# A change to a kernel

A Trainium2 kernel in raw Bass. Each change is traced through the code before it is run; then its result is given, and at the end why.

## The inputs

From the reference program:

~~~python
D_MODEL = 1024
BATCH = 1
SEQ = 256
DEPTH = 2
HEAD_DIM = 64
BLOCK = 128
ROPE_THETA = 10000.0
EPS = 1e-6
NEG = -1e30
N_BRANCH = 3
BRANCH_WIDTH = D_MODEL // 4
SB_HEADS = BRANCH_WIDTH // HEAD_DIM
MLA_HEADS = 4
MLA_V = BRANCH_WIDTH // MLA_HEADS
MLA_NOPE = 64
MLA_ROPE = 32
MLA_Q_LORA = D_MODEL // 4
MLA_KV_LORA = D_MODEL // 8
DIL_CONFIGS = ((128, 1), (512, 4), (2048, 16))
DIL_HEADS = BRANCH_WIDTH // HEAD_DIM
SB_COLS = 3 * SB_HEADS * HEAD_DIM
MLA_COLS = MLA_Q_LORA + MLA_KV_LORA + MLA_ROPE
DIL_COLS = len(DIL_CONFIGS) * 3 * DIL_HEADS * HEAD_DIM
GATE_COLS = N_BRANCH * D_MODEL
IN_COLS = SB_COLS + MLA_COLS + DIL_COLS + GATE_COLS
N_GROUPS = 4
EXPERTS_PER_GROUP = 4
N_EXPERTS = N_GROUPS * EXPERTS_PER_GROUP
TOP_K = 2
D_EXPERT = D_MODEL // 4
kernel_name = "hybrid_sb_mla_dilated_hmoe"
_drawn_inputs = setup_inputs
def setup_inputs(seed: int = 0) -> dict:
    key = jax.random.key(seed)
    ks = jax.random.split(key, 24)
    f32 = jnp.float32
    def nrm(k, shape, fan_in):
        return jax.random.normal(k, shape, f32) * (fan_in ** -0.5)
    def gain(k, shape):
        return 1.0 + 0.02 * jax.random.normal(k, shape, f32)
    x = jax.random.normal(ks[0], (BATCH, SEQ, D_MODEL), f32)
    offset = jax.random.randint(ks[1], (BATCH, 1), 0, 4096, dtype=jnp.int32)
    positions = offset + jnp.arange(SEQ, dtype=jnp.int32)[None, :]
    return {
        "x": x,
        "positions": positions,
        "g_mix": gain(ks[2], (DEPTH, D_MODEL)),
        "w_in": nrm(ks[3], (DEPTH, D_MODEL, IN_COLS), D_MODEL),
        "g_q_lat": gain(ks[4], (DEPTH, MLA_Q_LORA)),
        "w_uq": nrm(ks[5], (DEPTH, MLA_Q_LORA, MLA_HEADS * (MLA_NOPE + MLA_ROPE)), MLA_Q_LORA),
        "g_kv_lat": gain(ks[6], (DEPTH, MLA_KV_LORA)),
        "w_ukv": nrm(ks[7], (DEPTH, MLA_KV_LORA, MLA_HEADS * (MLA_NOPE + MLA_V)), MLA_KV_LORA),
        "w_branch": nrm(ks[8], (DEPTH, N_BRANCH, BRANCH_WIDTH, D_MODEL), BRANCH_WIDTH),
        "w_out": nrm(ks[9], (DEPTH, D_MODEL, D_MODEL), D_MODEL),
        "g_ffn": gain(ks[10], (DEPTH, D_MODEL)),
        "w_group_router": nrm(ks[11], (DEPTH, D_MODEL, N_GROUPS), D_MODEL),
        "b_group_router": 0.01 * jax.random.normal(ks[12], (DEPTH, N_GROUPS), f32),
        "w_expert_router": nrm(ks[13], (DEPTH, D_MODEL, N_EXPERTS), D_MODEL),
        "b_expert_router": 0.01 * jax.random.normal(ks[14], (DEPTH, N_EXPERTS), f32),
        "w_gate": nrm(ks[15], (DEPTH, N_EXPERTS, D_MODEL, D_EXPERT), D_MODEL),
        "w_up": nrm(ks[16], (DEPTH, N_EXPERTS, D_MODEL, D_EXPERT), D_MODEL),
        "w_down": nrm(ks[17], (DEPTH, N_EXPERTS, D_EXPERT, D_MODEL), D_EXPERT),
        "g_final": gain(ks[18], (D_MODEL,)),
    }
def setup_inputs(seed=0):
    import zlib
    import numpy as np
    out = dict(_drawn_inputs(seed))
    spreads = {}
    factors = {'g_q_lat': 8.0,
     'g_kv_lat': 6.711,
     'b_group_router': 3.814,
     'b_expert_router': 4.615,
     'g_final': 2.904}
    for name, (base, spread) in spreads.items():
        noise = np.random.default_rng([zlib.crc32(name.encode()), seed]).standard_normal(out[name].shape)
        drawn = base * np.exp(spread * noise) if base else spread * noise
        out[name] = __import__('jax').numpy.asarray(drawn.astype(out[name].dtype))
    for name, factor in factors.items():
        out[name] = (out[name] * factor).astype(out[name].dtype)
    return out
~~~

## The kernel

This version passes the check below. Parts that the changes do not touch are left out, as marked.

~~~python
import numpy as np
D_MODEL = 1024
SEQ = 256
DEPTH = 2
HEAD = 64
THETA = 10000.0
EPS = 1e-6
NEG = -1e30
P = 128
TILES = SEQ // P
CHUNKS = D_MODEL // P
BRANCHES = 3
WIDTH = D_MODEL // 4
HEADS = WIDTH // HEAD
NOPE, ROPE = 64, 32
MLA_QK = NOPE + ROPE
# ... lines 17 to 20 left out
RAW_SLOTS = 4
SPLIT_SLOTS = 3
# ... lines 23 to 27 left out
MIX_UNITS = len(MIX)
# ... lines 29 to 31 left out
GROUP_UNITS = len(MOE_SPLIT)
MOE_UNITS = GROUPS * GROUP_UNITS
MOE_SLOTS = SPLIT_SLOTS + 1
DOWN_SLOTS = PER_GROUP
assert MIX_UNITS % RAW_SLOTS == MIX_UNITS % SPLIT_SLOTS == 0
# ... lines 37 to 47 stand in the diff
PJ += [(f"moe_norm{c}", "dve") for c in range(4)] + [("logits", "dve"), ("rank", "dve")]
PJ_INDEX = {name: i for i, (name, _) in enumerate(PJ)}
PJ_BANKS = 3
# ... lines 51 to 62 stand in the diff
    _at += _n
CONST_COLS = _at
FRONT_COLS = CONST["before"][0]
# ... lines 66 to 70 left out
def build(nc, x, positions, mix_weights, moe_weights, params, g_final, constants, out):
# ... lines 72 to 77 left out
    def place(name, shape, dtype=F32, at=None):
        size = 4 * int(np.prod(shape[1:]))
        if at is None:
            at = cursor[0]
            cursor[0] += (size + 31) // 32 * 32
        return nc.alloc_sbuf_tensor_at(name, shape, dtype, offset=at), at
# ... lines 84 to 92 left out
    hTf, hTf_at = place("hTf", [P, CHUNKS, SEQ])
# ... lines 94 to 112 left out
    rope = {k: tables[:, i, :] for i, k in enumerate(("sin64", "sin96", "cos64", "cos96"))}
# ... lines 114 to 125 left out
    dq, dk, dv = ([place(f"d{g}{c}", [P, 2, SEQ])[0] for g in range(3)] for c in "qkv")
    mq, _ = place("mq", [P, HEADS, SEQ])
    mk, _ = place("mk", [P, HEADS, SEQ])
# ... lines 129 to 131 left out
    sbq, sbq_at = place("sbq", [P, 2, SEQ])
    sbk, _ = place("sbk", [P, 2, SEQ])
    sbv, _ = place("sbv", [P, TILES, WIDTH])
# ... lines 135 to 142 stand in the diff
    full_turns, _ = place("full_turns", [P, 4, SEQ], F32, dil_at + 6144)
    end_mix = cursor[0]
# ... lines 145 to 173 left out
    def const(name, rows=P):
        a, b = CONST[name]
        return cst[0:rows, a:b]
# ... lines 177 to 182 left out
    with ctx:
        ps = ctx.enter_context(nc.psum_tensor("ps", [P, 8, 512], F32))
        def sem(name):
            return ctx.enter_context(nc.semaphore(name))
        OV = ps[:, 3, :]
# ... lines 188 to 193 left out
        def alone(eng, sem_, value):
            eng.wait_ge(sem_, value)
            eng.sem_inc(waits_carried, 1)
        def two(ap):
            return ap.rearrange("p (b n) -> p b n", b=2)
        def pj(name):
            return ps[:, PJ_INDEX[name] % PJ_BANKS, :]
# ... lines 201 to 208 left out
        pj_full, pj_act, pj_dve = sem("pj_full"), sem("pj_act"), sem("pj_dve")
# ... lines 210 to 212 left out
        angles_ready, tables_ready = sem("angles_ready"), sem("tables_ready")
# ... lines 214 to 219 left out
        lat_sq_ready, lat_full, lat_var, lat_rstd = (sem("lat_sq_ready"), sem("lat_full"),
                                                     sem("lat_var"), sem("lat_rstd"))
        norm_diag_ready, stat_cleared = sem("norm_diag_ready"), sem("stat_cleared")
# ... lines 223 to 228 stand in the diff
        tr_full, pT_ready = sem("tr_full"), sem("pT_ready")
        av_done = sem("av_done")
# ... lines 231 to 252 left out
        def pj_emptied(name):
            i = PJ_INDEX[name]
            who = PJ[i][1]
            return who, sum(w == who for _, w in PJ[:i + 1])
# ... lines 257 to 262 stand in the diff
            w = 128 * (b + 1)
            return [(b, g * w, w, g) for g in range(3)]
        @block.sync
        def _(sp):
            def load(n, slot, src, width):
                sp.wait_ge(split_lo, n + 1)
                sp.dma_start(raw[:, slot, 0:width], src).then_inc(weights_landed[slot], 16)
            def load_down(e, src, q=None):
# ... lines 271 to 276 left out
                sp.dma_start(w_down[:, e, :], src).then_inc(down_landed[e], 16)
# ... lines 278 to 287 left out
            with sp.Fori(0, DEPTH) as layer:
                alone(sp, routed, layer + 1)
                before = sp.value_load(rounds[0:1, 0:1], min_val=0, max_val=2 * DEPTH)
# ... lines 291 to 315 left out
        def _(act):
            def split(u, width=UNIT, hi=None):
                slot = u % RAW_SLOTS
                hi = w_hi[:, u % SPLIT_SLOTS, :] if hi is None else hi
                act.wait_ge(weights_landed[slot], 16 * (landed + u // RAW_SLOTS + 1))
                act.activation(hi[:, 0:width], raw[:, slot, 0:width], ACT.Copy).then_inc(split_hi, 1)
            act.dma_start(cst[:, 0:FRONT_COLS], constants[:, 0:FRONT_COLS]).then_inc(front_landed, 16)
            act.dma_start(pos_i[:, :], positions.broadcast_to([P, SEQ])).then_inc(pos_landed, 16)
# ... lines 324 to 339 left out
            act.dma_start(gfin[:, :], g_final.broadcast_to([P, D_MODEL])).then_inc(gfin_landed, 16)
            with act.Fori(0, DEPTH) as layer:
                alone(act, routed, layer + 1)
                before = act.value_load(rounds[0:1, 0:1], min_val=0, max_val=2 * DEPTH)
                landed = act.snap(layer * (MIX_UNITS // RAW_SLOTS) + before * (MOE_UNITS // RAW_SLOTS))
                def full(name):
                    act.wait_ge(pj_full, layer * len(PJ) + PJ_INDEX[name] + 1)
# ... lines 347 to 354 left out
                def copy(name, dst, src=None):
                    full(name)
                    act.activation(dst, pj(name) if src is None else src, ACT.Copy).then_inc(pj_act, 1)
                with act.If(1 - layer):
                    split(0)
                for c in range(4):
                    act.wait_ge(pj_dve, layer * PJ_TOTAL["dve"] + c + 1)
                    act.activation(hT_hi[:, 2 * c:2 * c + 2, :], hTf[:, 2 * c:2 * c + 2, :],
                                   ACT.Copy).then_inc(hT_hi_ready, 1)
# ... lines 364 to 369 stand in the diff
                copy("sbk", sbk[:, :, :])
                after(2)
                full("cq")
                act.activation(lat_sq[:, 0:2, :], pj("cq"), ACT.Square)
# ... lines 374 to 376 left out
                act.activation(two(sb_a[:, 1024:1536]), TR2, ACT.Abs, scale=HEAD ** -0.5).then_inc(act_chain, 1)
                after(3)
                act.activation(lat_sq[:, 2, :], pj("ckv")[:, 0:SEQ], ACT.Square).then_inc(lat_sq_ready, 1)
# ... lines 380 to 387 left out
                with act.If(1 - layer):
                    act.wait_ge(front_landed, 16)
                    act.wait_ge(const_landed, 16)
                    for name in ("ident", "before", "ones"):
                        act.activation(exact(name), const(name), ACT.Copy)
                    act.wait_ge(angles_ready, 1)
# ... lines 394 to 423 stand in the diff
                    rows = ((0, 128), (128, 384)) if kind == "mla" else ((0, 384 * (b + 1)),)
                    for i, (lo, hi) in enumerate(rows):
                        ins = act.activation(probs[:, j % 2, lo:hi], probs[:, j % 2, lo:hi], ACT.Exp,
# ... lines 427 to 429 left out
                def out_of_transposes(j):
# ... lines 431 to 433 left out
                    if j == 0:
                        act.wait_ge(roped, (layer + 1) * len(ROTATIONS))
                    elif j == HEADS:
                        act.wait_ge(ov_full, layer * BRANCHES + 2)
                    elif j >= 1:
                        act.wait_ge(av_done, layer * (len(JOBS) - 2) + j - (j > HEADS))
                    act.activation(pT[:, 0:n, :], TR[:, 0:128 * n], ACT.Copy).then_inc(pT_ready, 1)
                exps(0)
                for i in range(12):
# ... lines 443 to 446 left out
                    act.activation(gates[:, i // 4, 2 * (i % 4):2 * (i % 4) + 2, :], pj(f"gate{i}"), ACT.Tanh,
                                   scale=0.5).then_inc(pj_act, 1)
# ... lines 449 to 473 left out
                def ahead(q, v):
                    n = v + SPLIT_SLOTS
                    landed = act.snap((layer + 1) * (MIX_UNITS // RAW_SLOTS) + q * (GROUP_UNITS // RAW_SLOTS))
                    act.wait_ge(weights_landed[n % RAW_SLOTS], 16 * (landed + n // RAW_SLOTS + 1))
# ... lines 478 to 542 left out
        def _(pool):
            def rsqrt(out_, in_, exponent):
                return pool.tensor_tensor(out_, in_, exponent, ALU.pow)
            def norm_rstd(n):
                alone(pool, squares_ready, TILES * (n + 1))
                pool.tensor_scalar(stat[:, 2:4], stat[:, 0:2], 1.0 / D_MODEL, EPS, ALU.mult,
                                   ALU.add).then_inc(pool_chain, 1)
                pool.wait_ge(pool_chain, n + 1)
                rsqrt(stat[:, 4:6], stat[:, 2:4], const("minus_half")[:, 0:2]).then_inc(rstd_ready, 1)
# ... lines 552 to 554 left out
                ins.then_inc(angles_chain, 1)
                pool.wait_ge(angles_chain, angle_steps[0])
            pool.wait_ge(front_landed, 16)
# ... lines 558 to 564 stand in the diff
            for half, lead in ((slice(0, 2), 0.0), (slice(2, 4), 0.25)):
                ins = pool.tensor_scalar(turns[:, half, :], tables[:, half, :], 1.0 / two_pi, lead, ALU.mult, ALU.add)
            step(ins)
            step(pool.tensor_scalar(turns[:, :, :], turns[:, :, :], 12582912.0, None, ALU.add))
# ... lines 569 to 571 left out
            for part in parts:
                step(pool.tensor_scalar(full_turns[:, :, :], turns[:, :, :], part, None, ALU.mult))
                step(pool.tensor_tensor(tables[:, :, :], tables[:, :, :], full_turns[:, :, :], ALU.subtract))
            step(pool.tensor_scalar(tables[:, 2:4, :], tables[:, 2:4, :], 0.25 * two_pi, None, ALU.add))
            pool.tensor_scalar(tables[:, :, :], tables[:, :, :], 3.1415925, -3.1415925, ALU.min,
                               ALU.max).then_inc(angles_ready, 1)
# ... lines 578 to 608 stand in the diff
                    pool.tensor_tensor(m, m, gates[:, 1, 2 * j:2 * j + 2, :], ALU.add).then_inc(pair_merged, 1)
                norm_rstd(layer * 2 + 1)
                def low_downs(r):
# ... lines 612 to 625 left out
        def _(dve):
# ... lines 627 to 636 left out
            def split(n, u, width=UNIT, slots=None):
                dve.wait_ge(split_hi, n + 1)
                hi, lo = slots or (w_hi[:, u % SPLIT_SLOTS, :], w_lo[:, u % SPLIT_SLOTS, :])
                dve.tensor_tensor(lo[:, 0:width], raw[:, u % RAW_SLOTS, 0:width],
                                  hi[:, 0:width].bitcast(F32), ALU.subtract).then_inc(split_lo, 1)
# ... lines 642 to 652 left out
            with dve.Fori(0, DEPTH) as layer:
                steps["layer"] = 0
                alone(dve, routed, layer + 1)
                before = dve.value_load(rounds[0:1, 0:1], min_val=0, max_val=2 * DEPTH)
# ... lines 657 to 660 left out
                def full(name):
                    dve.wait_ge(pj_full, layer * len(PJ) + PJ_INDEX[name] + 1)
                def after(u):
                    split(first + u + SPLIT_SLOTS, u + SPLIT_SLOTS, slot_width(u + SPLIT_SLOTS))
                def scaled_transposes(prefix, gain, c):
                    full(f"{prefix}{c}")
                    g = param(gain)[:, 2 * c:2 * c + 2].unsqueeze(2).broadcast_to([P, 2, SEQ])
# ... lines 668 to 683 stand in the diff
                ins.then_inc(norm_diag_ready, 1)
                chain(dve.tensor_copy(par[:, :], all_params[:, layer, :]))
# ... lines 686 to 727 left out
                dve.tensor_scalar(stat[:, 56:58], OV[:, 0:2], 1.0 / WIDTH, EPS, ALU.mult, ALU.add)
                dve.tensor_scalar(stat[:, 58:60], OV[:, 2:4], 1.0 / P, EPS, ALU.mult,
                                  ALU.add).then_inc(lat_var, 1)
                after(6)
                dve.wait_ge(lat_rstd, layer + 1)
# ... lines 733 to 739 stand in the diff
                    ins = dve.scalar_tensor_tensor(out=lat[:, c, :], in0=lat[:, c, :], scalar=gain,
                                                   in1=OV[:, (c // 2) * SEQ:(c // 2 + 1) * SEQ], op0=ALU.mult, op1=ALU.mult)
# ... lines 742 to 747 left out
                for z, lo, hi, _ in blocks:
                    ins = dve.tensor_tensor(two(sb_b[:, lo:hi]), z, two(sb_b[:, lo:hi]), ALU.add)
# ... lines 750 to 761 stand in the diff
                    dve.tensor_tensor(o_lo[n][:, :, :], OV.rearrange("p (c t) -> p c t", c=2),
# ... lines 763 to 782 stand in the diff
                    w = 768 if b == 1 else 384
                    mask = const("mla_mask" if kind == "mla" else f"dil_mask{b}")
                    chain(dve.scalar_tensor_tensor(out=probs[:, j % 2, 0:w], in0=SC[:, 0:w], scalar=
                                                   (MLA_QK if kind == "mla" else HEAD) ** -0.5, in1=mask,
                                                   op0=ALU.mult, op1=ALU.add))
                    rows = ((0, 128), (128, 384)) if kind == "mla" else ((0, w),)
# ... lines 789 to 792 left out
                def normalised(j):
# ... lines 794 to 796 left out
                    rows = ((0, 128), (128, 384)) if kind == "mla" else ((0, w),)
# ... lines 798 to 803 left out
                def merge(n, j):
                    full(f"branch{n}_{j}")
                    dst = (merged if n == 0 else gates[:, n])[:, 2 * j:2 * j + 2, :]
# ... lines 807 to 809 left out
                    ins.then_inc(pj_dve, 1)
                    if n == 2:
                        dve.wait_ge(pair_merged, layer * 4 + j + 1)
                        dve.wait_ge(pj_dve, layer * PJ_TOTAL["dve"] + pj_emptied(f"branch2_{j}")[1])
                        m = merged[:, 2 * j:2 * j + 2, :]
                        dve.tensor_tensor(m, m, dst, ALU.add).then_inc(merged_done, 1)
                def low_merged(j):
                    dve.wait_ge(m_hi_ready, layer * 4 + j + 1)
                    dve.scalar_tensor_tensor(out=m_lo[:, 2 * j:2 * j + 2, :], in0=merged[:, 2 * j:2 * j + 2, :],
                                             scalar=0.5, in1=m_hi[:, 2 * j:2 * j + 2, :].bitcast(F32),
                                             op0=ALU.mult, op1=ALU.subtract).then_inc(m_ready, 1)
# ... lines 821 to 848 left out
                dve.tensor_tensor(xt[:, 0, :], xt[:, 0, :], SC, ALU.add).then_inc(x_mixed, 1)
                dve.wait_ge(mix_full, layer + 1)
                dve.tensor_tensor(xt[:, 1, :], xt[:, 1, :], TR, ALU.add).then_inc(x_mixed, 1)
                for c in range(4):
# ... lines 853 to 855 left out
                    dve.tensor_tensor(hTf[:, 4 * h:4 * h + 4, t * P:(t + 1) * P],
                                      pj(f"moe_norm{c}").rearrange("p (c t) -> p c t", c=4), gain,
                                      ALU.mult).then_inc(pj_dve, 1)
# ... lines 859 to 864 left out
                ins.then_inc(pj_dve, 1)
                dve.wait_ge(pj_dve, layer * PJ_TOTAL["dve"] + pj_emptied("logits")[1])
# ... lines 867 to 890 left out
                dve.tensor_reduce(stat[:, 44:45], pj("rank")[:, 8:12], AX.X, ALU.max).then_inc(pj_dve, 1)
# ... lines 892 to 915 left out
                        ins = dve.tensor_scalar(sel[:, t, :].bitcast(F32R), const("iota"),
                                                slot_of[:, bass.ds(g + t * GROUPS, 1)], None, ALU.is_equal)
# ... lines 918 to 921 left out
                def gathered(q, i):
                    dve.wait_ge(gather_full, 2 * q + i + 1)
                    gain = param("g_ffn")[:, 4 * i:4 * i + 4].unsqueeze(2).broadcast_to([P, 4, P])
                    dve.tensor_tensor(xgf[:, 4 * i:4 * i + 4, :],
                                      TR[:, 512 * i:512 * (i + 1)].rearrange("p (c s) -> p c s", s=P), gain,
                                      ALU.mult).then_inc(xgf_ready, 1)
# ... lines 928 to 935 left out
                def group(r, g, last):
                    q = dve.snap(r * GROUPS + g)
                    next_scombs = dve.snap(r * (GROUPS - 1) + g)
                    def hidden(e):
# ... lines 940 to 942 left out
                        dve.scalar_tensor_tensor(out=hid[:, e % 2, :], in0=th[:, e % 2, :], scalar=1.0,
                                                 in1=GU[e % 2][:, 0:WIDTH], op0=ALU.add,
                                                 op1=ALU.mult).then_inc(dve_gchain, 1)
                        dve.wait_ge(dve_gchain, q * PER_GROUP + e + 1)
                        dve.scalar_tensor_tensor(out=hid[:, e % 2, :], in0=hid[:, e % 2, :],
                                                 scalar=scomb[:, e:e + 1], in1=GU[e % 2][:, WIDTH:2 * WIDTH],
                                                 op0=ALU.mult, op1=ALU.mult).then_inc(hid_ready, 1)
# ... lines 950 to 1004 left out
                def one_pass(r, first_of_layer=False):
# ... lines 1006 to 1024 left out
                    dve.tensor_scalar(slot_of[:, :], slot_of[:, :], -float(P), None, ALU.add).then_inc(dve_pchain, 1)
# ... lines 1026 to 1038 left out
        def _(pe):
# ... lines 1040 to 1046 left out
            def at(pair, *index):
                return tuple(w[(slice(None), *index)] for w in pair)
            def use(n):
# ... lines 1050 to 1052 left out
            with pe.Fori(0, DEPTH) as layer:
                alone(pe, routed, layer + 1)
                before = pe.value_load(rounds[0:1, 0:1], min_val=0, max_val=2 * DEPTH)
                first = pe.snap(layer * MIX_UNITS + before * MOE_UNITS)
                def bank(name):
                    i = PJ_INDEX[name]
                    if i >= PJ_BANKS:
                        who, count = pj_emptied(PJ[i - PJ_BANKS][0])
                        pe.wait_ge({"act": pj_act, "dve": pj_dve}[who], layer * PJ_TOTAL[who] + count)
                    return pj(name)
                def normed_transposes():
                    for c2 in range(4):
# ... lines 1065 to 1070 left out
                        ins.then_inc(pj_full, 1)
                def project(u, fills, cols, act_in=hT, chunks=CHUNKS, wait=None, between=None):
                    w = weights(u, chunks * cols, cols)
                    use(first + u)
                    for i, (name, parts) in enumerate(fills):
# ... lines 1076 to 1078 left out
                        for col, n, to in parts:
                            for k in range(chunks):
                                if wait is not None and (col, k % 2) == (0, 0):
# ... lines 1082 to 1084 left out
                        ins.then_inc(pj_full, 1)
                def features(name, wait=None):
                    project(MIX.index(name), [(name, [(0, P, 0), (P, P, SEQ)])], WIDTH, wait=wait)
                def tokens(name):
# ... lines 1089 to 1091 left out
                    b = bank(name)
                    for t in range(TILES):
                        for k in range(CHUNKS):
                            ins = product(b[:, t * WIDTH:(t + 1) * WIDTH], at(hT, k, slice(t * P, (t + 1) * P)),
                                          at(w, k), k == 0, k == CHUNKS - 1)
# ... lines 1097 to 1109 stand in the diff
                    return slice(HEAD * (h % 2), HEAD * (h % 2) + HEAD)
                pe.wait_ge(norm_diag_ready, layer + 1)
# ... lines 1112 to 1127 left out
                for t in range(TILES):
                    for c in range(3):
                        col = TILES * (c // 2) + t
                        ins = pe.matmul(OV[:, col:col + 1], lat_sq[:, c, t * P:(t + 1) * P], const("ones")[:, 0:1],
# ... lines 1132 to 1138 stand in the diff
                          stop=True).then_inc(lat_spread, 1)
                pe.wait_ge(strict_ready, layer + 1)
                near, far = sb_c[:, 0:1024], sb_c[:, 1024:1536]
                for i in range(2):
                    pe.matmul(SC[:, i * 512:(i + 1) * 512], const("later"), near[:, i * 512:(i + 1) * 512],
                              start=True, stop=False)
                    pe.matmul(SC[:, i * 512:(i + 1) * 512].rearrange("p (h t) -> p h t", t=SEQ)[:, :, P:SEQ],
                              const("ones"), far[:, i * 256:(i + 1) * 256].rearrange("p (h t) -> p h t", t=P),
                              start=False, stop=True)
                for i in range(2):
                    ins = pe.matmul(TR[:, 512 * i:512 * i + 256], const("later"), far[:, i * 256:(i + 1) * 256],
# ... lines 1150 to 1157 stand in the diff
                                          for i in range(2)], HEADS * MLA_QK, act_in=latq, chunks=2)
                features("d1q")
                pe.wait_ge(w_ready, layer + 1)
                for h in range(HEADS):
                    to = OV[half(h), (h // 2) * SEQ:(h // 2 + 1) * SEQ]
                    cols = slice(h * HEAD, (h + 1) * HEAD)
                    i = place_of(h)
                    pe.matmul(to, sbv[:, 0, cols], sb_b[:, i * SEQ:(i + 1) * SEQ], start=True, stop=False)
# ... lines 1166 to 1173 stand in the diff
                latkv = (lat_hi, lat_lo)
                for i in range(2):
                    b = bank(f"ukv{i}")
                    for h in range(2):
                        col = (2 * i + h) * NOPE
                        ins = product(b[:, h * SEQ:(h + 1) * SEQ], at(w, 0, slice(col, col + P)),
                                      at(latkv, 2), True, True)
                    ins.then_inc(pj_full, 1)
                b = bank("ukvv")
                for t in range(TILES):
                    ins = product(b[:, t * WIDTH:(t + 1) * WIDTH], at(latkv, 2, slice(t * P, (t + 1) * P)),
# ... lines 1185 to 1198 stand in the diff
                        pe.wait_ge(max_ready, layer * len(JOBS) + j)
                    if kind == "mla":
                        pe.wait_ge(roped, layer * len(ROTATIONS) + 5)
                        act_has("ukvv")
                    else:
                        pe.wait_ge(roped, layer * len(ROTATIONS) + 9)
# ... lines 1205 to 1219 left out
                def values(j):
# ... lines 1221 to 1224 left out
                    to = OV[half(h), (h // 2) * SEQ:(h // 2 + 1) * SEQ]
# ... lines 1226 to 1268 left out
                for c in range(4):
# ... lines 1270 to 1275 left out
                    ins.then_inc(pj_full, 1)
                b = bank("logits")
                router = param("router").rearrange("p (k n) -> p k n", n=GROUPS + EXPERTS)
                for t, acc in enumerate((b, OV)):
                    for k in range(CHUNKS):
                        if k % 4 == 0:
                            c = 2 * t + k // 4
                            pe.wait_ge(pj_dve, layer * PJ_TOTAL["dve"] + pj_emptied(f"moe_norm{c}")[1])
                        ins = pe.matmul(acc[:, 0:GROUPS + EXPERTS], hTf[:, k, t * P:(t + 1) * P], router[:, k, :],
                                        start=k == 0, stop=k == CHUNKS - 1)
                ins.then_inc(pj_full, 1)
# ... lines 1287 to 1293 left out
                ins.then_inc(pj_full, 1)
# ... lines 1295 to 1325 left out
                def group(r, g, last):
# ... lines 1327 to 1335 left out
                    def down(e):
# ... lines 1337 to 1340 left out
                        if e < 3:
                            for who, ready in (("pool", pool_down_ready), ("dve", dve_down_ready)):
                                shares = DOWN_LOW[who]
                                if any(share[0] == e for share in shares):
                                    pe.wait_ge(ready, len(shares) * q + sum(share[0] <= e for share in shares))
# ... lines 1346 to 1348 left out
                        for i, (f, n) in enumerate(order if e == 3 else sorted(order)):
                            cols = slice(n * 512, (n + 1) * 512)
                            rows = slice(f * D_MODEL + n * 512, f * D_MODEL + (n + 1) * 512)
# ... lines 1352 to 1395 left out
def shape_constants():
    c = {}
    i = np.arange(P)
    c["ident"] = np.eye(P)
# ... lines 1400 to 1413 stand in the diff
    causal = np.where(key[None, :] <= query[:, None], 0.0, NEG)
    c["mla_mask"] = np.concatenate([causal[:P, :P], causal[P:, :]], 1)
    span = query[:, None] - key[None, :]
    dil = [np.where((span >= 0) & (span <= w) & (span % d == 0), 0.0, NEG) for w, d in DIL]
    c["dil_mask0"] = np.concatenate([m[:P, :P] for m in dil], 1)
    c["dil_mask1"] = np.concatenate([m[P:, :] for m in dil], 1)
    f32 = np.float32
    for dim, rows, lo in ((HEAD, P, 0), (ROPE, MLA_QK, NOPE)):
        inv = f32(THETA) ** (-np.arange(0, dim, 2, dtype=f32) / f32(dim))
        col = np.zeros((P, 1), f32)
# ... lines 1424 to 1429 stand in the diff
    out = np.zeros((P, CONST_COLS), f32)
    for name, (lo, hi) in CONST.items():
        out[:, lo:hi] = c[name]
# ... lines 1433 to 1440 left out
def lay_out(inputs):
# ... lines 1442 to 1444 left out
    col = {}
    at = 0
    for name, n in (("sbq", 256), ("sbk", 256), ("sbv", 256), ("cq", 256), ("ckv", 128), ("kr", 32)):
        col[name] = (at, n)
# ... lines 1449 to 1456 left out
    for layer in range(DEPTH):
        w_in = inputs["w_in"][layer]
        for u, name in enumerate(MIX):
            if name == "kr":
                lo, n = col[name]
# ... lines 1462 to 1464 left out
            elif name in col:
                lo, n = col[name]
# ... lines 1467 to 1478 left out
        for g in range(GROUPS):
            for u, name in enumerate(MOE):
# ... lines 1481 to 1483 left out
                else:
                    rows = slice(0, 512) if name[0] == "A" else slice(512, 1024)
# ... lines 1486 to 1496 left out
        for name, (lo, hi) in PARAM.items():
# ... lines 1498 to 1516 left out
~~~

## The check

Each version is built for the chip and then run in the instruction-level simulator with its race detector on. The run must end, and the outputs must be finite and agree with the reference within bounds. A version can fail by a data race, a semaphore race, a deadlock, NaN or inf, wrong values, a read of memory that it has not written, or a refusal by the build. The simulator fills memory that was never written with NaN and refuses most reads of bytes that still belong to an earlier tile.

## Change 1, to the kernel above

~~~diff
--- before.py
+++ after.py
@@ -37,11 +37,8 @@
 assert GROUP_UNITS % RAW_SLOTS == GROUP_UNITS % MOE_SLOTS == 0
 PJ = [(f"norm{c}", "dve") for c in range(4)]
 PJ += [(n, "act") for n in ("sbq", "sbk", "cq", "ckv", "sbv", "kr", "d0q")]
-PJ += [("sw_kr", "dve"), ("d0k", "act"), ("d0v", "act"), ("sw_d0q", "dve"), ("sw_d0k", "dve"),
-       ("uq0", "act"), ("uq1", "act"), ("d1q", "act"), ("sw_mq0", "dve"), ("sw_mq1", "dve"),
-       ("ukv0", "act"), ("ukv1", "act"), ("ukvv", "act"), ("d1k", "act"), ("sw_d1q", "dve"),
-       ("d1v", "act"), ("d2q", "act"), ("sw_d1k", "dve"), ("d2k", "act"), ("sw_d2q", "dve"),
-       ("d2v", "act"), ("sw_d2k", "dve")]
+PJ += [(n, "act") for n in ("d0k", "d0v", "uq0", "uq1", "d1q", "ukv0", "ukv1", "ukvv", "d1k", "d1v", "d2q",
+                            "d2k", "d2v")]
 PJ += [(f"gate{i}", "act") for i in range(6)] + [(f"branch0_{j}", "dve") for j in range(4)]
 PJ += [(f"gate{i}", "act") for i in range(6, 12)]
 PJ += [(f"branch{n}_{j}", "dve") for n in (1, 2) for j in range(4)]
@@ -51,12 +48,16 @@
 PJ_TOTAL = {who: sum(w == who for _, w in PJ) for who in ("act", "dve")}
 LAST_FILL = [{"uq": "uq1", "ukv": "ukvv"}.get(name, f"{name}_3" if name[:6] == "branch" else name)
              for name in MIX[:-4]]
-ROTATIONS = ["sw_kr", "sw_d0q", "sw_d0k", "sw_mq0", "sw_mq1", "sw_d1q", "sw_d1k", "sw_d2q", "sw_d2k"]
+ROTATIONS = ["kr", "d0q", "d0k", "uq0", "uq1", "d1q", "d1k", "d2q", "d2k"]
+ROPE_PLACES = 3
+SWAP_BLOCKS = {name: [(64, 80, 16), (80, 64, 16)] if name in ("kr", "uq0", "uq1") else
+               [(row, row ^ 32, 32) for row in range(0, P, 32)] for name in ROTATIONS}
 JOBS = [("mla", h, None) for h in range(HEADS)] + [("dil", h, b) for h in range(HEADS) for b in range(2)]
 CONST = {}
 _at = 0
-for _name, _n in (("ident", 128), ("minus_half", 4), ("freq64", 1), ("freq96", 1), ("before", 128),
-                  ("later", 128), ("ones", 128), ("swap64", 128), ("swap96", 128), ("iota", 128),
+for _name, _n in (("ident", 128), ("minus_half", 4), ("freq64", 1), ("freq96", 1), ("signed64", 1),
+                  ("signed96", 1), ("before", 128),
+                  ("later", 128), ("ones", 128), ("iota", 128),
                   ("sb_mask", 256), ("mla_mask", 384), ("dil_mask0", 384), ("dil_mask1", 768),
                   ("first4", 4), ("first16", 16)):
     CONST[_name] = (_at, _at + _n)
@@ -135,8 +136,8 @@
     probs, _ = place("probs", [P, 2, 768], F32, sbq_at)
     pT, pT_at = place("pT", [P, 6, P])
     kr, _ = place("kr", [P, SEQ], F32, pT_at)
-    rope_tmp = [place("rope_tmp0", [P, 2, SEQ], F32, pT_at + 1024)[0],
-                place("rope_tmp1", [P, 2, SEQ], F32, hTf_at + 3072)[0]]
+    swapped = [place(f"swapped{i}", [P, 2, SEQ], F32, at)[0]
+               for i, at in enumerate((pT_at + 1024, hTf_at + 3072, hTf_at + 6144))]
     pos_i, _ = place("pos_i", [P, SEQ], I32, dil_at)
     pos_f, _ = place("pos_f", [P, SEQ], F32, dil_at + 1024)
     turns, _ = place("turns", [P, 4, SEQ], F32, dil_at + 2048)
@@ -223,6 +224,7 @@
         diag_ready, lat_spread = sem("diag_ready"), sem("lat_spread")
         lat_normed, lat_hi_ready, lat_ready = sem("lat_normed"), sem("lat_hi_ready"), sem("lat_ready")
         kr_roped = sem("kr_roped")
+        swapped_landed = [sem(f"swapped_landed{i}") for i in range(ROPE_PLACES)]
         roped, rope_chain = sem("roped"), sem("rope_chain")
         sc_full, max_ready, exp_ready, probs_ready = (sem("sc_full"), sem("max_ready"),
                                                       sem("exp_ready"), sem("probs_ready"))
@@ -257,6 +259,9 @@
         def moe_slot(v):
             slot = v % MOE_SLOTS
             return (extra_hi[:, :], extra_lo[:, :]) if slot == SPLIT_SLOTS else (w_hi[:, slot, :], w_lo[:, slot, :])
+        def swaps_landed(i):
+            counts = [len(SWAP_BLOCKS[name]) for name in ROTATIONS]
+            return sum(counts[i % ROPE_PLACES:i + 1:ROPE_PLACES]), sum(counts[i % ROPE_PLACES::ROPE_PLACES])
         def spans(h, b, kind):
             if kind == "mla":
                 return [(0, 0, 128, None), (1, 128, 256, None)]
@@ -364,6 +369,17 @@
                 with act.If(1 - layer):
                     for u in range(1, SPLIT_SLOTS):
                         split(u)
+                def swap_halves(name, src):
+                    i = ROTATIONS.index(name)
+                    act.wait_ge(pj_act, layer * PJ_TOTAL["act"] + pj_emptied(name)[1])
+                    if i == 2:
+                        act.wait_ge(lat_spread, layer + 1)
+                    if i >= ROPE_PLACES:
+                        act.wait_ge(roped, layer * len(ROTATIONS) + i - ROPE_PLACES + 1)
+                    h = src.shape[1]
+                    for to, row, n in SWAP_BLOCKS[name]:
+                        act.dma_start(swapped[i % ROPE_PLACES][to:to + n, 0:h, :],
+                                      src[row:row + n, :, :]).then_inc(swapped_landed[i % ROPE_PLACES], 16)
                 after(0)
                 copy("sbq", sbq[:, :, :])
                 after(1)
@@ -394,30 +410,38 @@
                     act.activation(tables[:, :, :], tables[:, :, :], ACT.Sin).then_inc(tables_ready, 1)
                 copy("kr", kr[0:MLA_QK, :], pj("kr")[0:MLA_QK, 0:SEQ])
                 after(6)
+                swap_halves("kr", kr[:, :].unsqueeze(1))
                 copy("d0q", dq[0][:, :, :])
                 after(7)
+                swap_halves("d0q", dq[0])
                 copy("d0k", dk[0][:, :, :])
                 act.wait_ge(lat_normed, layer + 1)
                 act.activation(lat_hi[:, :, :], lat[:, :, :], ACT.Copy).then_inc(lat_hi_ready, 1)
                 act.wait_ge(logw_ready, layer + 1)
                 act.activation(sb_b[:, :], sb_b[:, :], ACT.Exp).then_inc(wexp_ready, 1)
                 after(8)
+                swap_halves("d0k", dk[0])
                 copy("d0v", dv[0][:, :, :])
                 after(9)
                 for i in range(2):
                     copy(f"uq{i}", mq[0:MLA_QK, 2 * i:2 * i + 2, :], pj(f"uq{i}")[0:MLA_QK, :])
                 after(10)
+                for i in range(2):
+                    swap_halves(f"uq{i}", mq[:, 2 * i:2 * i + 2, :])
                 copy("d1q", dq[1][:, :, :])
                 act.wait_ge(ov_full, layer * BRANCHES + 1)
                 act.activation(o_hi[0][:, :, :], OV, ACT.Copy).then_inc(o_hi_ready, 1)
                 for i in range(2):
                     copy(f"ukv{i}", mk[0:NOPE, 2 * i:2 * i + 2, :], pj(f"ukv{i}")[0:NOPE, :])
                 copy("ukvv", mv[:, :, :])
+                swap_halves("d1q", dq[1])
                 after(11)
                 for u, name, dst in ((12, "d1k", dk[1]), (13, "d1v", dv[1]),
                                      (14, "d2q", dq[2]), (15, "d2k", dk[2]), (16, "d2v", dv[2])):
                     after(u)
                     copy(name, dst[:, :, :])
+                    if u in (13, 15, 16):
+                        swap_halves(*{13: ("d1k", dk[1]), 15: ("d2q", dq[2]), 16: ("d2k", dk[2])}[u])
                 def exps(j):
                     kind, h, b = JOBS[j]
                     act.wait_ge(max_ready, layer * len(JOBS) + j + 1)
@@ -558,7 +582,7 @@
             norm_rstd(0)
             pool.wait_ge(pos_landed, 16)
             step(pool.tensor_copy(pos_f[:, :], pos_i[:, :]))
-            for i, freq in enumerate(("freq64", "freq96", "freq64", "freq96")):
+            for i, freq in enumerate(("signed64", "signed96", "freq64", "freq96")):
                 ins = pool.tensor_scalar(tables[:, i, :], pos_f[:, :], const(freq), None, ALU.mult)
             step(ins)
             two_pi = 2 * np.pi
@@ -578,31 +602,36 @@
             with pool.Fori(0, DEPTH) as layer:
                 alone(pool, routed, layer + 1)
                 before = pool.value_load(rounds[0:1, 0:1], min_val=0, max_val=2 * DEPTH)
-                def rotate(name, dst, use, rows, cos):
+                def rotate(name, dst, rows, cos, sin):
                     i = ROTATIONS.index(name)
-                    if i == 1:
-                        alone(pool, roped, layer * len(ROTATIONS) + 1)
-                    alone(pool, pj_act, layer * PJ_TOTAL["act"] + pj_emptied(use)[1])
+                    landed, of_layer = swaps_landed(i)
+                    alone(pool, swapped_landed[i % ROPE_PLACES], 16 * (layer * of_layer + landed))
                     alone(pool, tables_ready, 1)
+                    if i == 0:
+                        alone(pool, lat_rstd, layer + 1)
+                    else:
+                        alone(pool, roped, layer * len(ROTATIONS) + i)
                     h = dst.shape[1]
-                    table = rope[cos][rows, :].unsqueeze(1).broadcast_to([dst.shape[0], h, SEQ])
-                    alone(pool, pj_dve, layer * PJ_TOTAL["dve"] + pj_emptied(name)[1])
-                    pool.tensor_tensor(dst, dst, table, ALU.mult).then_inc(rope_chain, 1)
+                    other = swapped[i % ROPE_PLACES][rows, 0:h, :]
+                    table = lambda k: rope[k][rows, :].unsqueeze(1).broadcast_to([dst.shape[0], h, SEQ])
+                    pool.tensor_tensor(other, other, table(sin), ALU.mult)
+                    pool.tensor_tensor(dst, dst, table(cos), ALU.mult).then_inc(rope_chain, 1)
                     alone(pool, rope_chain, layer * len(ROTATIONS) + i + 1)
-                    return pool.tensor_tensor(dst, dst, rope_tmp[i % 2][rows, 0:h, :], ALU.add)
+                    return pool.tensor_tensor(dst, dst, other, ALU.add)
                 pool.wait_ge(lat_var, layer + 1)
                 rsqrt(stat[:, 60:64], stat[:, 56:60], const("minus_half")).then_inc(lat_rstd, 1)
-                rows = slice(0, MLA_QK)
-                rotate("sw_kr", kr[rows, :].unsqueeze(1), "kr", rows, "cos96").then_inc(kr_roped, 1)
+                rows = slice(NOPE, MLA_QK)
+                rotate("kr", kr[rows, :].unsqueeze(1), rows, "cos96", "sin96").then_inc(kr_roped, 1)
                 alone(pool, kr_roped, layer + 1)
-                pool.tensor_copy(mk[NOPE:MLA_QK, :, :],
-                                 kr[NOPE:MLA_QK, :].unsqueeze(1).broadcast_to([ROPE, HEADS, SEQ])).then_inc(roped, 1)
-                for name, dst in (("d0q", dq[0]), ("d0k", dk[0])):
-                    rotate(f"sw_{name}", dst[:, :, :], name, slice(0, P), "cos64").then_inc(roped, 1)
-                for i in range(2):
-                    rotate(f"sw_mq{i}", mq[rows, 2 * i:2 * i + 2, :], f"uq{i}", rows, "cos96").then_inc(roped, 1)
-                for name, dst in (("d1q", dq[1]), ("d1k", dk[1]), ("d2q", dq[2]), ("d2k", dk[2])):
-                    rotate(f"sw_{name}", dst[:, :, :], name, slice(0, P), "cos64").then_inc(roped, 1)
+                pool.tensor_copy(mk[rows, :, :],
+                                 kr[rows, :].unsqueeze(1).broadcast_to([ROPE, HEADS, SEQ])).then_inc(roped, 1)
+                for name, dst in (("d0q", dq[0]), ("d0k", dk[0]), ("uq0", mq[rows, 0:2, :]), ("uq1", mq[rows, 2:4, :]),
+                                  ("d1q", dq[1]), ("d1k", dk[1]), ("d2q", dq[2]), ("d2k", dk[2])):
+                    if name[0] == "u":
+                        ins = rotate(name, dst, rows, "cos96", "sin96")
+                    else:
+                        ins = rotate(name, dst[:, :, :], slice(0, P), "cos64", "sin64")
+                    ins.then_inc(roped, 1)
                 for j in range(4):
                     alone(pool, pj_dve, layer * PJ_TOTAL["dve"] + pj_emptied(f"branch1_{j}")[1])
                     m = merged[:, 2 * j:2 * j + 2, :]
@@ -668,16 +697,6 @@
                     dve.tensor_tensor(hTf[:, 2 * c:2 * c + 2, :],
                                       pj(f"{prefix}{c}").rearrange("p (c t) -> p c t", c=2), g,
                                       ALU.mult).then_inc(pj_dve, 1)
-                def rotate(name, rows, width, sin):
-                    full(name)
-                    dve.wait_ge(tables_ready, 1)
-                    i = ROTATIONS.index(name)
-                    if i >= 2:
-                        dve.wait_ge(roped, layer * len(ROTATIONS) + i - 1)
-                    h = width // SEQ
-                    swapped = pj(name)[rows, 0:width].rearrange("p (h t) -> p h t", t=SEQ)
-                    table = rope[sin][rows, :].unsqueeze(1).broadcast_to([rows.stop - rows.start, h, SEQ])
-                    dve.tensor_tensor(rope_tmp[i % 2][rows, 0:h, :], swapped, table, ALU.mult).then_inc(pj_dve, 1)
                 dve.wait_ge(rstd_ready, layer * 2 + 1)
                 for t in range(TILES):
                     ins = dve.tensor_scalar(norm_diag[:, t, :], const("ident"), stat[:, 4 + t:5 + t], None, ALU.mult)
@@ -733,7 +752,6 @@
                 for i in range(4):
                     ins = dve.tensor_scalar(lat_diag[:, i, :], const("ident"), stat[:, 60 + i:61 + i], None, ALU.mult)
                 ins.then_inc(diag_ready, 1)
-                rotate("sw_kr", slice(0, MLA_QK), SEQ, "sin96")
                 dve.wait_ge(lat_spread, layer + 1)
                 for c in range(3):
                     gain = param("g_q")[:, c:c + 1] if c < 2 else param("g_kv")
@@ -750,12 +768,10 @@
                 ins.then_inc(logw_ready, 1)
                 after(8)
                 rows = slice(0, P)
-                rotate("sw_d0q", rows, 512, "sin64")
                 dve.wait_ge(wexp_ready, layer + 1)
                 for z, lo, hi, w in blocks:
                     ins = strict(sb_b, lo, hi, w)
                 ins.then_inc(w_ready, 1)
-                rotate("sw_d0k", rows, 512, "sin64")
                 after(9)
                 def low_o(n):
                     dve.wait_ge(o_hi_ready, layer * BRANCHES + n + 1)
@@ -763,20 +779,14 @@
                                       o_hi[n][:, :, :].bitcast(F32), ALU.subtract).then_inc(o_ready, 1)
                 rows = slice(0, MLA_QK)
                 low_o(0)
-                for i in range(2):
-                    rotate(f"sw_mq{i}", rows, 512, "sin96")
                 after(10)
                 after(11)
                 rows = slice(0, P)
                 after(12)
-                rotate("sw_d1q", rows, 512, "sin64")
                 after(13)
                 after(14)
-                rotate("sw_d1k", rows, 512, "sin64")
                 after(15)
-                rotate("sw_d2q", rows, 512, "sin64")
                 after(16)
-                rotate("sw_d2k", rows, 512, "sin64")
                 def masked(j):
                     kind, h, b = JOBS[j]
                     dve.wait_ge(sc_full, layer * len(JOBS) + j + 1)
@@ -1097,13 +1107,6 @@
                     ins.then_inc(pj_full, 1)
                 def act_has(name):
                     pe.wait_ge(pj_act, layer * PJ_TOTAL["act"] + pj_emptied(name)[1])
-                def swap(name, src, rows, perm):
-                    act_has(name)
-                    b = bank(f"sw_{SWAPS[name]}")
-                    pe.matmul(b[0:rows, 0:int(np.prod(src.shape[1:]))], const(perm, rows)[:, 0:rows], src,
-                              start=True, stop=True).then_inc(pj_full, 1)
-                SWAPS = {"kr": "kr", "d0q": "d0q", "d0k": "d0k", "uq0": "mq0", "uq1": "mq1",
-                         "d1q": "d1q", "d1k": "d1k", "d2q": "d2q", "d2k": "d2k"}
                 def place_of(h):
                     return 2 * (h % 2) + h // 2
                 def half(h):
@@ -1132,7 +1135,6 @@
                                         start=c != 1, stop=c != 0)
                 ins.then_inc(lat_full, 1)
                 features("d0q")
-                swap("kr", kr[0:MLA_QK, :], MLA_QK, "swap96")
                 features("d0k")
                 pe.wait_ge(diag_ready, layer + 1)
                 pe.matmul(OV, const("ones"), lat_diag[:, :, :].rearrange("p a b -> p (a b)"), start=True,
@@ -1150,8 +1152,6 @@
                                     start=True, stop=True)
                 ins.then_inc(after_full, 1)
                 tokens("d0v")
-                swap("d0q", dq[0][:, :, :], P, "swap64")
-                swap("d0k", dk[0][:, :, :], P, "swap64")
                 pe.wait_ge(lat_ready, layer + 1)
                 latq = (lat_hi[:, 0:2, :], lat_lo[:, 0:2, :])
                 project(MIX.index("uq"), [(f"uq{i}", [((2 * i + h) * MLA_QK, MLA_QK, h * SEQ) for h in range(2)])
@@ -1166,8 +1166,6 @@
                     ins = pe.matmul(to[:, P:SEQ], sbv[:, 1, cols], sb_b[:, 1024 + i * P:1024 + (i + 1) * P],
                                     start=False, stop=True)
                 ins.then_inc(ov_full, 1)
-                for i in range(2):
-                    swap(f"uq{i}", mq[0:MLA_QK, 2 * i:2 * i + 2, :], MLA_QK, "swap96")
                 u = MIX.index("ukv")
                 w = weights(u, 512, 512)
                 use(first + u)
@@ -1185,14 +1183,10 @@
                                   at(w, 0, slice(WIDTH, 2 * WIDTH)), True, True)
                 ins.then_inc(pj_full, 1)
                 features("d1k")
-                swap("d1q", dq[1][:, :, :], P, "swap64")
                 tokens("d1v")
                 features("d2q")
-                swap("d1k", dk[1][:, :, :], P, "swap64")
                 features("d2k")
-                swap("d2q", dq[2][:, :, :], P, "swap64")
                 tokens("d2v")
-                swap("d2k", dk[2][:, :, :], P, "swap64")
                 def scores(j):
                     kind, h, b = JOBS[j]
                     if j >= 1:
@@ -1400,14 +1394,6 @@
     c["before"] = i[:, None] < i[None, :]
     c["later"] = i[:, None] > i[None, :]
     c["ones"] = np.ones((P, P))
-    swap = np.zeros((P, P))
-    for f in range(P):
-        swap[(f + 32 if f % 64 < 32 else f - 32), f] = -1 if f % 64 < 32 else 1
-    c["swap64"] = swap
-    swap = np.zeros((P, P))
-    for f in range(NOPE, MLA_QK):
-        swap[(f + 16 if f < NOPE + 16 else f - 16), f] = -1 if f < NOPE + 16 else 1
-    c["swap96"] = swap
     c["iota"] = np.broadcast_to(i, (P, P))
     query, key = np.arange(SEQ), np.arange(SEQ)
     c["sb_mask"] = key[:P, None] < query[None, :]
@@ -1424,6 +1410,7 @@
         for f in range(lo, rows):
             col[f, 0] = inv[(f - lo) % (dim // 2)]
         c["freq64" if dim == HEAD else "freq96"] = col
+        c["signed64" if dim == HEAD else "signed96"] = np.where((i[:, None] - lo) % dim < dim // 2, -col, col)
     c["first4"] = np.broadcast_to(np.arange(4, 0, -1), (P, 4))
     c["first16"] = np.broadcast_to(np.arange(16, 0, -1), (P, 16))
     c["minus_half"] = np.full((P, 4), -0.5)
~~~

### Trace

1. Inventory of the diff.
 - PJ loses nine `sw_*` entries.
 - ROTATIONS is renamed; ROPE_PLACES and SWAP_BLOCKS are new.
 - CONST gains `signed64/96` and loses `swap64/96`.
 - `rope_tmp` (2 places) becomes `swapped` (3 places), at pT_at+1024, hTf_at+3072 and hTf_at+6144.
 - Three semaphores `swapped_landed` and the helper `swaps_landed` are added.
 - ACT gains `swap_halves`, DMAs from its queue.
 - Pool tables 0 and 1 use signed frequencies; pool `rotate` does both products.
 - DVE loses `rotate`; PE loses `swap`.
 - The host constants change to match.

2. Are the PJ banks still consistent? The PE fills norm0-3, sbq, sbk, cq, ckv, sbv, kr, d0q, d0k, d0v, uq0, uq1, d1q, ukv0, ukv1, ukvv, d1k, d1v, d2q, d2k, d2v, the order of the new list. ACT empties from kr onward in the same order. `bank` waits on entry i-3: d0v on kr, uq0 on d0q, uq1 on d0k, d1q on d0v. All counts but the literal `c + 1` of ACT's wait before the hT_hi copies come from PJ_INDEX and PJ_TOTAL, and norm0-3 keep their place at the front of PJ, so none is stale.

3. Signs. The old permutation gave f the value -src[f+32] when f%64<32, else src[f-32]. SWAP_BLOCKS gives (0,32,32), (32,0,32), (64,96,32), (96,64,32), that is dst 0..31 from 32..63 and so on. `signed64` is -col for i%64<32, and sin(-a) = -sin(a). For rope96, (64,80,16) and (80,64,16) swap the halves, and (i-64)%32<16 makes rows 64-79 negative. Range reduction adds 12582912.0 = 1.5*2^23, which rounds negative turns as well; the clamp is symmetric. Indices 0 and 1 of tables are sin64 and sin96. Values match.

4. Are the new constants loaded in time? They stand before "before", so they lie inside FRONT_COLS = 128+4+1+1+1+1 = 136. Pool waits `front_landed` before reading. The array width is CONST_COLS, and every CONST name has an entry in c.

5. Rows of the MLA rotation. Pool now takes rows 64:96 only. Rows 0:64 formerly met cos 1 and sin 0, so leaving them as copied is equal. mk is filled on rows 64:96 from kr, as before. `other` rows 64:96 are exactly those the two DMAs write; kr uses 0:1 of the middle dimension, uq 0:2. No unwritten bytes are read.

6. DMA source readiness. `act.wait_ge(pj_act, layer*TOTAL + pj_emptied(name)[1])` precedes each dma_start on the issuing queue, so the ACT copy has completed. Pool multiplies dst in place only after the full `swapped_landed` count, hence after the DMA reads. Pool's dropped pj_act wait is covered by this chain.

7. Semaphore arithmetic. Block counts are 2,4,4,2,2,4,4,4,4. Place 0 gets 2,2,4 = 8; place 1 gets 4,2,4 = 10; place 2 gets 4,4,4 = 12. For i=4, layer 1: 16*(10+6) = 256. For i=8, layer 1: 16*(12+12) = 384. The Trainium skill's DMA page warns that two DMAs sharing a semaphore can satisfy an intermediate count. Could rotation i+3 add to place i%3 early? ACT waits roped >= 9*layer+i-2 before issuing it, which pool raises only after its wait for rotation i. Each awaited value is the total of all DMAs issued, so no mix-up occurs.

8. Reuse of a place. i=3 waits roped 1, raised by the mk copy after kr_roped, hence after the last read of swapped0. i=8 waits roped 6, raised by d1q's add. The four blocks of one rotation write disjoint partitions.

9. Pool chain. The product into `other` carries no increment; the product into dst does. Is `other` complete when rope_chain fires? The GPSIMD page says an instruction completes when all eight cores are done, and a core begins N+1 after its share of N. The later product completes only when all eight cores are done, each of them past its share of the former, so the later increment covers the former.

10. Deadlock. ACT can stall on roped 1 at uq0. Pool needs swapped_landed[0] (issued), tables_ready, and its own rsqrt after lat_var. ACT has passed lat_normed, which follows lat_rstd, so lat_var was raised. uq1 needs rotation 1, d1q rotation 2; their DMAs are already issued. d1k at u=13 needs uq0's rotation, d2q uq1's, d2k d1q's, each issued earlier. Pool waits on nothing from DVE in between. The lat_spread wait at i=2 follows lat_normed, and DVE raises that after lat_spread. No cycle.

11. Aliasing. kr takes pT 0-1023, swapped0 1024-3071; pT is 6*128*4 = 3072 bytes. ACT's first pT write waits for all nine roped. hTf is 8*256*4 = 8192 bytes; swapped1 is 3072-5119 and swapped2 6144-8191, inside it. The readers of hTf for hT finish before PE can project d0q, since the products use both halves of hT, and ACT has copied d0q before the i=1 DMA.

12. Could another tenant of hTf meet the earlier d0q DMA or the new third place? lat_sq is 3072 bytes and lat_diag 2048; their addresses are in lines left out. The d0k DMA follows lat_spread, lat_normed and logw_ready, so lat_diag's reader is done. For swapped1 the DMA may run while DVE builds lat_diag; the printed lines do not place lat_diag there. Unresolved, but the guard at i=2 fits a lat_diag overlapping only the third place.

13. Later readers. PE waits roped +5 for MLA (kr, d0q, d0k, uq0, uq1 = 5) and +9 for dilated. mq rows 0:64 come under act_has("ukvv"). hTf is rewritten by moe_norm after all scores, thus after roped 9. The ordering by the removed DVE rotations is replaced by sc_full before `masked`, and w_ready needs only wexp_ready.

14. Legality. SBUF-to-SBUF copies of fp32 on the ACT queue need no cast. Partitions come from dim 0. Pool operands are all in SBUF, starting at partition 64 or 0.

15. Weighing: no fault follows from the printed lines. The riskiest access is the DMA into hTf_at+6144, closed by `act.wait_ge(lat_spread, layer + 1)`; the earlier DMA into hTf_at+3072 leaves a residue through unseen addresses. The forecast is a pass.

Verdict before the run: it passes the check (chance of passing: 80 in 100).

### Result

The version passed the check.

## Why change 1 passed

A near version failed with a data race:

~~~text
RaceCondition: Serialization hazard (Pool instruction with Q7 core 4 reading SBUF partitions 64-79 then Pool instruction with Q7 core 0 reading SBUF partitions 64-79): the earlier instruction is Pool instruction #25 and engine Pool is only synchronized with Pool instructions through #24 when the current instruction issues; two Q7 cores both reading, or both writing, the same 16 SBUF partitions at the same time can corrupt data and hang the Pool engine (seen on trn2 hardware). Make the Pool engine wait for the earlier instruction's completion before it issues the current one.
Earlier instruction:
[cut]
~~~

From that version to this one:

~~~diff
--- before.py
+++ after.py
@@ -608,5 +608,7 @@
                     alone(pool, swapped_landed[i % ROPE_PLACES], 16 * (layer * of_layer + landed))
                     alone(pool, tables_ready, 1)
-                    if i >= 1:
+                    if i == 0:
+                        alone(pool, lat_rstd, layer + 1)
+                    else:
                         alone(pool, roped, layer * len(ROTATIONS) + i)
                     h = dst.shape[1]
~~~

The easiest break is Pool's own order when the start partition moves. `rsqrt(stat[:, 60:64], ...)` covers 128 partitions from 0, so its core 4 reads 64-79. The change then narrows the first rotation to `rows = slice(NOPE, MLA_QK)`, start 64, where core 0 reads 64-79. Waits on `swapped_landed` and `tables_ready` say nothing about that rsqrt.

`if i == 0: alone(pool, lat_rstd, layer + 1)` holds it: `lat_rstd` is raised by the rsqrt itself. The near version had only `if i >= 1`, and its message gives exactly core 4, then core 0, on 64-79, with Pool instruction #25 unfinished. The printed part of the message does not name the pair, but the only lines that differ add a wait on this rsqrt's own increment, and with them the race is gone.

Later changes of start are covered by `alone(pool, roped, layer * len(ROTATIONS) + i)`: mk copy (64) to d0q (0), d0k (0) to uq0 (64), uq1 (64) to d1q (0). The deciding rule, two Q7 cores reading the same 16 partitions, comes from the message and is real on trn2.

In the kernel before, rotations started at 0; the mk copy at 64 stood between `alone(pool, kr_roped, layer + 1)` and the `i == 1` wait on `roped`. The fixed version was not run on a chip.

The trace in hindsight. No step decided the real risk. Step 14 records operands "starting at partition 64 or 0" and stops there; step 9 asks about cores only inside one rotation, where the start does not change. Step 10 mentions the rsqrt only for deadlock, and step 15 ranks a DMA into hTf as riskiest, leaving the `lat_rstd` wait unexamined.

One detail of step 7 is false: before the DMAs of rotation i+3, ACT waits for `roped` at 9*layer+i+1; the value 9*layer+i-2 is the one awaited before rotation i itself. The conclusion stands, since Pool raises the right value only at the end of rotation i. The other recounts hold: places total 8, 10 and 12 blocks, and the awaited values 256 and 384 are right.

Step 12 rested on left-out addresses of lat_sq and lat_diag, and its guess about why `i == 2` waits stays a guess. The pass settles that the detector found no race there in the simulator, not where lat_diag lies.

To carry over. When a change gives Pool instructions different start partitions, map each operand's 16-partition blocks to cores counted from its start, and for every pair in which different cores both read, or both write, one block, find a wait that covers the earlier instruction's completion, or an explicit drain, including for unrelated work such as a statistics rsqrt.
